# A change to a kernel

A Trainium2 kernel in raw Bass. Each change is traced through the code before it is run; then its result is given, and at the end why.

## The inputs

From the reference program:

~~~python
D_MODEL = 1024
BATCH = 1
SEQ = 256
DEPTH = 1
DEC_BATCH = 8
DEC_SEQ = 8
PAST_LEN = 1024
PAGE_SIZE = 128
GLA_HEADS = 4
GLA_DK = D_MODEL // 2 // GLA_HEADS
GLA_DV = D_MODEL // GLA_HEADS
GLA_LOWRANK = 16
GLA_GATE_NORM = 16.0
GLA_CHUNK = 16
MOBA_HEADS = 8
MOBA_HD = 64
MOBA_BLOCK = 256
MOBA_TOPK = 3
MOBA_QCHUNK = 16
ROPE_THETA = 10000.0
N_EXPERTS = 32
TOP_K = 4
D_FF = D_MODEL
SWIGLU_LIMIT = 7.0
SWIGLU_ALPHA = 1.702
MOE_BLOCK = 128
EPS = 1e-6
GLA_KW = GLA_HEADS * GLA_DK
GLA_VW = GLA_HEADS * GLA_DV
MOBA_W = MOBA_HEADS * MOBA_HD
IN_SPLITS = (GLA_KW, GLA_KW, GLA_VW, GLA_VW, GLA_LOWRANK, MOBA_W, MOBA_W, MOBA_W, D_MODEL, D_MODEL)
IN_WIDTH = 2 * GLA_KW + 2 * GLA_VW + GLA_LOWRANK + 3 * MOBA_W + 2 * D_MODEL
kernel_name = 'hybrid_gla_moba_moe_decode_step'
_drawn_inputs = setup_inputs
def setup_inputs(seed: int = 0) -> dict:
    key = jax.random.key(seed)
    ks = jax.random.split(key, 32)
    n_pages = PAST_LEN // PAGE_SIZE
    n_used = DEC_BATCH * n_pages
    n_pool = n_used + (n_used + 3) // 4
    def nrm(k, shape, scale):
        return jax.random.normal(k, shape, jnp.float32) * scale
    D = D_MODEL
    return {
        'x_prompt': nrm(ks[0], (BATCH, SEQ, D), 1.0),
        'x_sample': nrm(ks[1], (DEC_BATCH, DEC_SEQ, D), 1.0),
        'cache_k': nrm(ks[2], (DEPTH, n_pool, PAGE_SIZE, MOBA_HEADS, MOBA_HD), 1.0),
        'cache_v': nrm(ks[3], (DEPTH, n_pool, PAGE_SIZE, MOBA_HEADS, MOBA_HD), 1.0),
        'state_gla': nrm(ks[4], (DEPTH, DEC_BATCH, GLA_HEADS, GLA_DK, GLA_DV), 1.0),
        'page_table': jax.random.permutation(ks[5], n_pool)[:n_used].reshape(DEC_BATCH, n_pages).astype(jnp.int32),
        'c_prompt': nrm(ks[6], (BATCH, D), 1.0),
        'c_sample': nrm(ks[7], (DEC_BATCH, D), 1.0),
        'w_ada': nrm(ks[8], (DEPTH, D, 6 * D), D ** -0.5),
        'b_ada': nrm(ks[9], (DEPTH, 6 * D), 0.01),
        'g_norm1': 1.0 + nrm(ks[10], (DEPTH, D), 0.02),
        'w_in': nrm(ks[11], (DEPTH, D, IN_WIDTH), D ** -0.5),
        'w_gla_a2': nrm(ks[12], (DEPTH, GLA_LOWRANK, GLA_KW), GLA_LOWRANK ** -0.5),
        'b_gla_a2': nrm(ks[13], (DEPTH, GLA_KW), 0.1),
        'g_gla_head': 1.0 + nrm(ks[14], (DEPTH, GLA_DV), 0.02),
        'w_proj_gla': nrm(ks[15], (DEPTH, GLA_VW, D), GLA_VW ** -0.5),
        'w_proj_moba': nrm(ks[16], (DEPTH, MOBA_W, D), MOBA_W ** -0.5),
        'w_out': nrm(ks[17], (DEPTH, D, D), D ** -0.5),
        'g_norm2': 1.0 + nrm(ks[18], (DEPTH, D), 0.02),
        'w_router': nrm(ks[19], (DEPTH, D, N_EXPERTS), D ** -0.5),
        'b_router': nrm(ks[20], (DEPTH, N_EXPERTS), 0.01),
        'w_gate_up': nrm(ks[21], (DEPTH, N_EXPERTS, D, 2 * D_FF), D ** -0.5),
        'b_gate_up': nrm(ks[22], (DEPTH, N_EXPERTS, 2 * D_FF), 0.01),
        'w_down': nrm(ks[23], (DEPTH, N_EXPERTS, D_FF, D), D_FF ** -0.5),
        'b_down': nrm(ks[24], (DEPTH, N_EXPERTS, D), 0.01),
        'g_final': 1.0 + nrm(ks[25], (D,), 0.02),
    }
def setup_inputs(seed=0):
    import zlib
    import numpy as np
    out = dict(_drawn_inputs(seed))
    spreads = {}
    factors = {'g_norm1': 2.721,
     'g_gla_head': 3.607,
     'b_gate_up': 38.225,
     'b_down': 55.177,
     'g_final': 7.639,
     'g_norm2': 3.526,
     'b_router': 6.247}
    for name, (base, spread) in spreads.items():
        noise = np.random.default_rng([zlib.crc32(name.encode()), seed]).standard_normal(out[name].shape)
        drawn = base * np.exp(spread * noise) if base else spread * noise
        out[name] = __import__('jax').numpy.asarray(drawn.astype(out[name].dtype))
    for name, factor in factors.items():
        out[name] = (out[name] * factor).astype(out[name].dtype)
    return out
~~~

## The kernel

This version passes the check below. Parts that the changes do not touch are left out, as marked.

~~~python
from contextlib import ExitStack
import concourse.bass as bass
from concourse import mybir
F32 = mybir.dt.float32
I32 = mybir.dt.int32
U32 = mybir.dt.uint32
ACT = mybir.ActivationFunctionType
ALU = mybir.AluOpType
AX = mybir.AxisListType.X
P = 128
D = 1024
KD = D // P
NP_TOK, NB, LS = 256, 8, 8
NS_TOK = NB * LS
T = NP_TOK + NS_TOK
# ... lines 16 to 18 left out
MH, HD = 8, 64
PAIRS = MH // 2
PAGE, NPAGES = 128, 8
BLOCK = 256
NBLK = PAGE * NPAGES // BLOCK
# ... lines 24 to 36 left out
SLOT = 4096
RING = 6
PRE = 4
# ... lines 40 to 50 left out
def constants():
# ... lines 52 to 58 left out
    for j, w in enumerate(LEVELS):
# ... lines 60 to 65 left out
    for b in range(NB):
# ... lines 67 to 69 left out
    for t, (t0, n) in enumerate(TILES):
# ... lines 71 to 85 left out
class Steps:
    def __init__(self, engine, sem):
        self.engine, self.sem, self.fixed, self.local, self.loop, self.per = engine, sem, 0, 0, None, 0
    def link(self, ins):
        ins.then_inc(self.sem, 1)
        self.local += 1
        done = self.fixed + self.local
        self.engine.wait_ge(self.sem, done if self.loop is None else self.loop * self.per + done)
    def enter(self, loop, per):
        self.fixed, self.local, self.loop, self.per = self.fixed + self.local, 0, loop, per
    def leave(self, times):
        assert self.local == self.per, (self.local, self.per)
        self.fixed, self.local, self.loop = self.fixed + times * self.per, 0, None
def decoder_layer(nc, x_prompt, x_sample, cache_k, cache_v, state_gla, page_table, c_prompt, c_sample,
                  w_ada, b_ada, g_norm1, w_in, w_gla_a2, b_gla_a2, g_gla_head, w_proj_gla, w_proj_moba,
                  w_out, g_norm2, w_router, b_router, w_gate_up, b_gate_up, w_down, b_down, g_final, consts,
                  y_prompt, y_sample, k_prompt, v_prompt, gla_prompt, k_sample, v_sample, gla_sample):
    with ExitStack() as ctx:
        def sb(name, shape, dt=F32):
            return ctx.enter_context(nc.sbuf_tensor(name, shape, dt))
        def sem(name):
            return ctx.enter_context(nc.semaphore(name))
        h2_rows = nc.dram_tensor("h2_rows", [T, D], F32, kind="Internal").ap()
        ring = sb("ring", [P, RING, SLOT])
        mem = sb("mem", [P, NMEM])
        late = ring[:, PRE:RING, :].rearrange("p a b -> p (a b)")
        def part(base, at, *dims):
            n = 1
            for d in dims:
                n *= d
            v = base[:, at:at + n]
            if len(dims) == 2:
                v = v.rearrange("p (a b) -> p a b", b=dims[1])
            if len(dims) == 3:
                v = v.rearrange("p (a b c) -> p a b c", b=dims[1], c=dims[2])
            return v
        cst = mem[:, 0:NCST]
        def const(name):
            a, n = CST[name]
            return mem[:, a:a + n]
        ident, ones = const("ident"), const("ones")
        o = NCST
        xT = part(mem, o, KD, T)
        hT = part(mem, o + 2560, KD, T)
        grT = part(mem, o + 5120, KD, T)
# ... lines 131 to 137 stand in the diff
        oTg = part(mem, o + 10752, KD, T)
        mqT = part(mem, o + 13312, PAIRS, T)
        mkT = part(mem, o + 14592, PAIRS, T)
        mv_tok = part(mem, o + 15872, 3, MH * HD)
        g0 = o + 17408
        state = part(mem, g0, GH, DV)
        o_tok = part(mem, g0 + 1024, D)
        q32, k32, q64, k64 = (part(mem, g0 + 3072 + 1024 * j, GH, NP_TOK) for j in range(4))
        q128 = part(mem, g0 + 2048, GH, NP_TOK)
        k128 = part(late, 5120, GH, NP_TOK)
        k_tok = part(late, 6144, 2, GH * DK)
        raw = part(mem, g0 + 3072, MH * HD)
        km = part(mem, g0 + 3072, 2, 8, DK)
        qm = part(late, 5120, 2, 8, NS_TOK)
# ... lines 152 to 156 left out
        kTs = part(mem, g0, PAIRS, PAGE * NPAGES)
# ... lines 158 to 160 left out
        qs = part(mem, g0 + 6336, PAIRS, 32)
# ... lines 162 to 247 left out
        ptab = sb("ptab", [P, NB * NPAGES], I32)
        ps = ctx.enter_context(nc.psum_tensor("ps", [P, 8, 512], F32))
        land = [sem(f"land{i}") for i in range(RING)]
        slot_used = sem("slot_used")
        s0_used = sem("s0_used")
        cst_in, vec_in, c_in, x_in_s, wsm_in, pt_in = (sem(n) for n in ("cst_in", "vec_in", "c_in", "x_land", "wsm_in", "pt_in"))
        dve_step, act_step, eps_sb = sem("dve_step"), sem("act_step"), sem("eps_sb")
        vecT_ps, vecT_sb, c_exp, c_silu, cT_ps, cT_sb = (sem(n) for n in ("vecT_ps", "vecT_sb", "c_exp", "c_silu", "cT_ps", "cT_sb"))
        xT_ps, xT_sb, sq_sb, ss_ps = (sem(n) for n in ("xT_ps", "xT_sb", "sq_sb", "ss_ps"))
        ada_ps, mod_rows, modT_ps, mod_done = (sem(n) for n in ("ada_ps", "mod_rows", "modT_ps", "mod_done"))
        hp_sb, h_done, hs_done, rms_sb = sem("hp_sb"), sem("h_done"), sem("hs_done"), sem("rms_sb")
        fm_ps, fm_sb, gr_sb, tm_ps, tm_sb = (sem(n) for n in ("fm_ps", "fm_sb", "gr_sb", "tm_ps", "tm_sb"))
        gla_d, gla_a, q128_sb = sem("gla_d"), sem("gla_a"), sem("q128_sb")
        kt_ps, kt_sb, km_sb, qm_sb, att_ps, att_sb, d_ps, s_new, o_part = (
            sem(n) for n in ("kt_ps", "kt_sb", "km_sb", "qm_sb", "att_ps", "att_sb", "d_ps", "s_new", "o_part"))
        o_sq, o_norm, ot_ps, ot_sb = (sem(n) for n in ("o_sq", "o_norm", "ot_ps", "ot_sb"))
        ms_ps, ms_max, ms_exp, mt_ps, mt_sb, mo_ps, mo_sb, mot_ps, mot_sb = (
            sem(n) for n in ("ms_ps", "ms_max", "ms_exp", "mt_ps", "mt_sb", "mo_ps", "mo_sb", "mot_ps", "mot_sb"))
        q_sb, kt2_ps, kt2_sb, cs_ps, cs_max, cs_exp, cp_ps, cp_a, cp_d, co_ps, co_sb, cot_ps, cot_sb = (
            sem(n) for n in ("q_sb", "kt2_ps", "kt2_sb", "cs_ps", "cs_max", "cs_exp", "cp_ps", "cp_a", "cp_d",
                             "co_ps", "co_sb", "cot_ps", "cot_sb"))
        pj_ps, pj_sb, sq2_sb, ss2_ps, rt_ps, h2t_ps, h2t_sb, h2_out = (
            sem(n) for n in ("pj_ps", "pj_sb", "sq2_sb", "ss2_ps", "rt_ps", "h2t_ps", "h2t_sb", "h2_out"))
        asg_in, lgf_ps, lgf_sb, picked, rank_ps, hot_sb, slots_ps, g_max, g_exp, ix_done, route_done = (
            sem(n) for n in ("asg_in", "lgf_ps", "lgf_sb", "picked", "rank_ps", "hot_sb", "slots_ps", "g_max", "g_exp",
                             "ix_done", "route_done"))
        v_land = [sem("v_land0"), sem("v_land1")]
        x_land = [sem("xg_land0"), sem("xg_land1")]
        b_land = [sem("b_land0"), sem("b_land1")]
        ix_sb, xe_ps, xe_sb, glu_sb, sig_sb, act_sb, at_ps, at_sb, y_sb = (
            sem(n) for n in ("ix_sb", "xe_ps", "xe_sb", "glu_sb", "sig_sb", "act_sb", "at_ps", "at_sb", "y_sb"))
        dve_moe, zero_sb, gfin_in, gate_x_sb, hot2_sb, gsl_ps, gsl_sb = (
            sem(n) for n in ("dve_moe", "zero_sb", "gfin_in", "gate_x_sb", "hot2_sb", "gsl_ps", "gsl_sb"))
# ... lines 281 to 299 stand in the diff
        for n in range(N_PRE):
            pages = N_CACHE <= n < N_PROJ
            if pages and (n - N_CACHE) % 2:
                continue
            total[n % PRE] += 16 * (NPAGES if pages else 1)
            landed[n] = total[n % PRE]
        land0 = total + [0, 0]
        used = {}
        for n, (g, q) in ada_of.items():
            used[n] = (ada_ps, 4 * g + q + 1)
        for j in range(4):
            used[N_BA + j] = (fm_ps, 33 + 4 * j)
        used[N_GQ], used[N_GK] = (fm_ps, 5), (fm_ps, 9)
        for c in range(5):
            used[N_TM[c]] = (tm_ps, 3 * c + 3)
        used[N_GR[0]], used[N_GR[1]] = (fm_ps, 17), (fm_ps, 21)
        for half in range(2):
# ... lines 317 to 323 stand in the diff
        def wait_item(eng, n):
            eng.wait_ge(land[n % PRE], landed[n])
        k_pages = cache_k[0].rearrange("n s h d -> n s (h d)")
        v_pages = cache_v[0].rearrange("n s h d -> n s (h d)")
        block = ctx.enter_context(nc.Block())
        @block.sync
        def _(sp):
            sp.dma_start(cst, consts).then_inc(cst_in, 16)
            sp.dma_start(craw[0:1, :], c_prompt).then_inc(c_in, 16)
            sp.dma_start(craw[1:9, :], c_sample).then_inc(c_in, 16)
            for vec, at, n in ((b_ada, V_BADA, 48), (g_norm1, V_G1, 8), (g_norm2, V_G2, 8), (b_gla_a2, V_BA2, 4), (g_gla_head, V_GH, 2)):
                sp.dma_start(vraw[at:at + n, :], vec[0].rearrange("(a b) -> a b", b=P)).then_inc(vec_in, 16)
            sp.dma_start(x_tok[:, 0:2, :], x_prompt[0].rearrange("(a p) d -> p a d", p=P)).then_inc(x_in_s, 16)
# ... lines 337 to 342 left out
            def load(n):
                if n >= PRE:
                    sp.wait_ge(*used[n - PRE])
                if n in w2d:
                    w, c0 = w2d[n]
                    sp.dma_start(item(n), w[:, c0:c0 + 512].rearrange("(k p) n -> p k n", p=P)).then_inc(land[n % PRE], 16)
                elif n in ada_of:
                    g, q = ada_of[n]
                    sp.dma_start(ring[:, n % PRE, :].rearrange("p (k n) -> p k n", k=2),
                                 w_ada[0, 2 * P * q:2 * P * (q + 1), 2048 * g:2048 * (g + 1)].rearrange("(k p) n -> p k n", p=P)).then_inc(land[n % PRE], 16)
                elif n in (N_S0, N_S0 + 1):
                    b = 4 * (n - N_S0)
                    sp.dma_start(ring[:, n % PRE, :].rearrange("p (b n) -> p b n", n=DV),
                                 state_gla[0, b:b + 4].rearrange("b h k v -> k (b h) v")).then_inc(land[n % PRE], 16)
                else:
                    sp.dma_start(ring[:, n % PRE, :].rearrange("p (k n) -> p k n", n=D),
                                 w_proj_moba[0].rearrange("(k p) n -> p k n", p=P)).then_inc(land[n % PRE], 16)
# ... lines 360 to 364 left out
            load(N_S0 - 1)
            sp.wait_ge(tm_sb, 15)
            sp.dma_start(v_prompt[0, 0].rearrange("(a p) h d -> p a (h d)", p=P), mv_tok[:, 0:2, :]).then_inc(v_out, 16)
            sp.dma_start(v_sample[0].rearrange("b l h d -> (b l) (h d)"), mv_tok[0:64, 2, :]).then_inc(v_out, 16)
            for n in range(N_S0, N_S0 + PRE):
                load(n)
            sp.wait_ge(s_new, 2 * GH)
            sp.dma_start(gla_prompt[0, 0].rearrange("h k v -> k h v"), state).then_inc(gs_out, 16)
            for half in range(2):
                sp.wait_ge(s_new, 2 * GH + 8 * GH)
                n = N_S0 + half
                sp.dma_start(gla_sample[0, 4 * half:4 * half + 4].rearrange("b h k v -> k (b h) v"),
                             ring[:, n % PRE, :].rearrange("p (b n) -> p b n", n=DV)).then_inc(s0_used, 16)
# ... lines 378 to 383 stand in the diff
                for j in range(NPAGES):
                    page = sp.value_load(ptab[0:1, bass.ds(b * NPAGES + j, 1)], min_val=0, max_val=cache_k.shape[1] - 1)
                    sp.dma_start(item(n)[:, j, :], k_pages[bass.ds(page, 1)].rearrange("o s n -> s (o n)")).then_inc(land[n % PRE], 16)
            for b in range(2):
                sp.wait_ge(*used[N_CACHE + 2 * b - PRE])
                key_pages(b, b)
            with sp.Fori(1, NB // 2) as i:
                for par in range(2):
                    b = i * 2 + par
                    sp.wait_ge(kt2_ps, b * 8 - 8)
                    sp.sem_inc(turns, 1)
                    key_pages(b, par)
            for n in range(N_PROJ, N_PRE):
                load(n)
            def expert_slot(e, s):
                if s < PRE:
                    sp.dma_start(ring[:, s, :].rearrange("p (k n) -> p k n", k=2),
                                 w_gate_up[0, bass.ds(e, 1), 2 * P * s:2 * P * (s + 1), :].rearrange("o (k p) n -> p (o k) n", p=P)).then_inc(land[s], 16)
                else:
                    k = s - PRE
                    sp.dma_start(ring[:, s, :].rearrange("p (k n) -> p k n", k=4),
                                 w_down[0, bass.ds(e, 1), 4 * P * k:4 * P * (k + 1), :].rearrange("o (k p) n -> p (o k) n", p=P)).then_inc(land[s], 16)
# ... lines 406 to 414 stand in the diff
                sp.wait_ge(h2t_sb, 2 * t + 2)
                sp.dma_start(h2_rows[t0:t0 + n, :], h2_tok[0:n, t, :]).then_inc(h2_out, 16)
            sp.wait_ge(hs_done, 2)
            sp.wait_ge(h_done, 2 * KD)
            expert_slot(0, PRE)
            expert_slot(0, PRE + 1)
            sp.wait_ge(zero_sb, 2)
            expert_bias(0, 0)
            expert_bias(1, 1)
            def expert_loads(e):
                for s in range(RING):
                    sp.wait_ge(slot_used, e * RING + (s + 1 - RING))
                    expert_slot(e, s)
            expert_loads(1)
            with sp.Fori(1, NE // 2) as i:
# ... lines 430 to 436 left out
            with sp.If(n_extra > 0):
                with sp.Fori(0, NX) as i:
                    with sp.If(i < n_extra):
# ... lines 440 to 442 left out
                        for s in range(RING):
                            expert_slot(e, s)
# ... lines 445 to 457 left out
        def _(pe):
# ... lines 459 to 465 left out
            for k in range(KD):
                if k >= 3:
                    pe.wait_ge(xT_sb, k - 2)
                for t, (t0, n) in enumerate(TILES):
# ... lines 470 to 479 left out
            def ada(g, q):
# ... lines 481 to 485 left out
                w = ring[:, N_ADA[g][q] % PRE, :].rearrange("p (k n) -> p k n", k=2)
# ... lines 487 to 511 left out
            def fm_item(n0, it):
                wait_item(pe, it)
                for m in range(4):
                    fm(n0 + m, item(it)[:, :, m * P:(m + 1) * P])
# ... lines 516 to 524 left out
            for c in range(5):
                wait_item(pe, N_TM[c])
                for t, (t0, n) in enumerate(TILES):
# ... lines 528 to 548 left out
            for j in range(8):
                which, p = divmod(j, 4)
                fm_free(21 + j)
                for t, (t0, n) in enumerate(TILES):
                    last = tr(ps[:, (21 + j) % 3, t0:t0 + n], rot[0:n, which, t, p * P:(p + 1) * P], n)
# ... lines 554 to 559 left out
            for t, (t0, n) in enumerate(TILES):
# ... lines 561 to 563 left out
            def att_scores(u):
# ... lines 565 to 568 left out
                for j, (kk, qq) in enumerate(((ekT, eqT), (elT, e0T), (k32, q32), (k64, q64))):
# ... lines 570 to 586 left out
            def o_transposes(t):
                n = TILES[t][1]
                pe.wait_ge(o_norm, GH * (t + 1))
                if t:
                    pe.wait_ge(ot_sb, t)
# ... lines 592 to 602 left out
            for h in range(GH):
# ... lines 604 to 617 left out
                def delta(c):
                    pe.wait_ge(s_new, max(2 * GH, x0 + c - 2))
                    if h == 0 and c == 2:
                        pe.wait_ge(ot_sb, 2)
# ... lines 622 to 624 left out
                for c in range(8):
                    prior = ring[:, (N_S0 + c // 4) % PRE, ((c % 4) * GH + h) * DV:((c % 4) * GH + h + 1) * DV]
# ... lines 627 to 631 left out
            pe.wait_ge(ot_sb, 3)
            def gate_job(n):
                it, m = N_BA + (n - 29) // 4, (n - 29) % 4
                wait_item(pe, it)
                if n >= 31:
                    pe.wait_ge(fm_sb, n - 1)
                for k in range(KD):
                    last = mm(ps[:, n % 2, 0:T], item(it)[:, k, m * P:(m + 1) * P], hT[:, k, :], start=k == 0, stop=k == KD - 1)
                last.then_inc(fm_ps, 1)
            def prompt_scores(h):
# ... lines 642 to 644 left out
                bank = 2 + h % 2
                mm(ps[:, bank, 0:128], mqT[q0:q0 + HD, p, 0:128], mkT[q0:q0 + HD, p, 0:128], start=True, stop=True)
                mm(ps[:, bank, 128:384], mqT[q0:q0 + HD, p, 128:256], mkT[q0:q0 + HD, p, 0:256], start=True, stop=True).then_inc(ms_ps, 1)
# ... lines 648 to 654 left out
            def prompt_values(h):
# ... lines 656 to 658 left out
                bank, hs = 6 + h % 2, slice(h * HD, (h + 1) * HD)
                mm(ps[:, bank, 0:HD], ptp[:, h % 2, 0:P], mv_tok[:, 0, hs], start=True, stop=True)
                mm(ps[:, bank, HD:2 * HD], ptp[:, h % 2, P:2 * P], mv_tok[:, 0, hs], start=True, stop=False)
                mm(ps[:, bank, HD:2 * HD], ptp[:, h % 2, 2 * P:3 * P], mv_tok[:, 1, hs], start=False, stop=True).then_inc(mo_ps, 1)
# ... lines 663 to 670 left out
            pe.wait_ge(mo_sb, MH)
            for p in range(PAIRS):
                for t in range(2):
                    last = tr(ps[:, 4 + p // 2, (p % 2) * 256 + t * P:(p % 2) * 256 + (t + 1) * P], om_tok[:, t, p * P:(p + 1) * P])
            last.then_inc(mot_ps, 1)
            pe.wait_ge(mot_sb, 2)
            pe.wait_ge(fm_sb, 45)
            def probs_copied(n):
                pe.wait_ge(cp_a, n)
                pe.wait_ge(cp_d, n)
            def cache_keys(b, half, par):
                nk = N_CACHE + 2 * par
                pe.wait_ge(land[nk % PRE], half * (16 * NPAGES) + landed[nk])
                for jj in range(2 * PAIRS):
# ... lines 685 to 690 stand in the diff
            def cache_scores(b):
                pe.wait_ge(kt2_sb, b * 8 + 8)
                pe.wait_ge(q_sb, b + 1)
                for f in range(2):
                    for p in range(PAIRS):
                        mm(ps[32 * p:32 * p + 32, 4 + f, :], qs[:, p, :], kTs[:, p, 512 * f:512 * f + 512], start=True, stop=True)
                for p in range(PAIRS):
                    last = mm(ps[32 * p:32 * p + 32, 6, 0:NS_TOK], qs[:, p, :], mkT[:, p, NP_TOK:T], start=True, stop=True)
                last.then_inc(cs_ps, 1)
            def cache_probs(b, keys_before):
                pe.wait_ge(kt2_sb, keys_before)
                pe.wait_ge(cs_exp, b + 1)
                for j in range(NPAGES):
                    last = tr(ps[:, j // 4, (j % 4) * P:(j % 4 + 1) * P], pex[:, j * P:(j + 1) * P])
                last = tr(ps[0:NS_TOK, 2, 0:P], pex[:, PAGE * NPAGES:])
                last.then_inc(cp_ps, 1)
            def cache_values(b, half, par):
                nv = N_CACHE + 2 * par + 1
                pe.wait_ge(v_land[par], (half + 1) * (16 * NPAGES))
                for j in range(NPAGES + 1):
                    for p in range(PAIRS):
                        if j < NPAGES:
                            last = mm(ps[32 * p:32 * p + 32, 7, 0:P], pts[:, j, 32 * p:32 * p + 32], item(nv)[:, j, p * P:(p + 1) * P],
                                      start=j == 0, stop=False)
                        else:
                            last = mm(ps[32 * p:32 * p + 32, 7, 0:P], pto[:, 32 * p:32 * p + 32],
                                      mv_tok[:, 2, p * P:(p + 1) * P], start=False, stop=True)
                last.then_inc(co_ps, 1)
            def cache_out(b):
                pe.wait_ge(co_sb, b + 1)
                tr(ps[:, 7, 0:P], osm).then_inc(cot_ps, 1)
            def square_sum(k):
                pe.wait_ge(sq2_sb, k + 1)
                last = mm(ps[:, 4, 0:T], ones, sq[:, k, :], start=k == 0, stop=k == KD - 1)
                if k == KD - 1:
# ... lines 726 to 743 stand in the diff
            cache_scores(0)
            cache_keys(1, 0, 1)
# ... lines 746 to 774 stand in the diff
            square_sum(6)
            square_sum(7)
            pe.wait_ge(hs_done, 2)
            for a in range(2):
                for j in range(4):
                    pe.wait_ge(h_done, KD + 4 * a + j + 1)
                    last = mm(ps[32 * j:32 * j + 32, 5, 0:T], w_rt[:, 4 * a + j, :], hT[:, 4 * a + j, :], start=a == 0, stop=a == 1)
            last.then_inc(lgf_ps, 1)
            pe.wait_ge(lgf_sb, 1)
            for t, (t0, n) in enumerate(TILES):
                last = mm(ps[0:n, 6, NE * t:NE * t + NE], lg_f[:, t0:t0 + n], const("stack"), start=True, stop=True)
            last.then_inc(rt_ps, 1)
            for t, (t0, n) in enumerate(TILES):
# ... lines 788 to 820 left out
            def xe_transposes(par, gathered):
                pe.wait_ge(x_land[par], gathered)
                pe.sem_inc(turns, 1)
# ... lines 824 to 831 left out
            def gate_up(par, n, weights):
                pe.wait_ge(xe_sb, n + 1)
                for s in range(PRE):
                    pe.wait_ge(land[s], weights + land0[s])
                    w = ring[:, s, :].rearrange("p (k n) -> p k n", k=2)
# ... lines 837 to 841 left out
            def down(par, n, weights, copied):
# ... lines 843 to 850 left out
                for s in range(2):
                    pe.wait_ge(land[PRE + s], weights)
                    w = ring[:, PRE + s, :].rearrange("p (k n) -> p k n", k=4)
# ... lines 854 to 857 left out
            def combine(par, t, bank, done):
                t0, n = TILES[t]
                for f in range(2):
                    rows = slice(64 * f, 64 * f + 64)
                    last = mm(ps[0:n, bank + f, :], spread[par][rows, t0:t0 + n], y_out[par][rows, :], start=True, stop=True)
                last.then_inc(done, 1)
            def expert(par, n, turn):
# ... lines 865 to 872 left out
                pe.sem_inc(turns, 1)
# ... lines 874 to 900 left out
            with pe.Fori(0, NE // 2 - 2) as i:
# ... lines 902 to 915 left out
            with pe.If(n_extra > 0):
                with pe.Fori(0, NX) as i:
                    with pe.If(i < n_extra):
# ... lines 919 to 930 left out
                        pe.sem_inc(turns, 1)
# ... lines 932 to 940 left out
        def _(act):
# ... lines 942 to 956 left out
            for n in range(13):
                act.wait_ge(fm_ps, n + 1)
                bank = ps[:, n % 3, 0:T]
                if n == 0:
                    a.copy(gaT[0:16, :], bank[0:16, :]).then_inc(fm_sb, 1)
                elif n < 5:
                    a.copy(gqT[:, n - 1, :], bank).then_inc(fm_sb, 1)
                elif n < 9:
                    a.copy(gkT[:, n - 5, :], bank).then_inc(fm_sb, 1)
                else:
                    h = n - 9
                    a.activation(elT[:, h, :], bank, ACT.Identity, bias=vT[:, V_BA2 + h:V_BA2 + h + 1]).then_inc(fm_sb, 1)
# ... lines 969 to 982 left out
            for n in range(21, 29):
                act.wait_ge(fm_ps, n + 1)
                which, p = divmod(n - 21, 4)
                a.copy((mqT, mkT)[which][:, p, :], ps[:, n % 3, 0:T]).then_inc(fm_sb, 1)
# ... lines 987 to 989 left out
            for t, (t0, n) in enumerate(TILES):
# ... lines 991 to 1002 left out
            for h in range(MH):
# ... lines 1004 to 1010 left out
                for t, (c0, c1) in enumerate(((0, P), (P, 3 * P))):
                    last = a.activation(e[:, c0:c1], x[:, c0:c1], ACT.Exp, scale=HD ** -0.5, bias=colB[:, 2 * (h % 2) + t:2 * (h % 2) + t + 1],
# ... lines 1013 to 1020 left out
            for f in range(2):
                a.copy(oTm[:, 2 * f:2 * f + 2, 0:NP_TOK], ps[:, 4 + f, :].rearrange("p (a b) -> p a b", b=NP_TOK)).then_inc(mot_sb, 1)
            def cache_keys(b):
                for jj in range(8):
                    act.wait_ge(kt2_ps, b * 8 + jj + 1)
                    f = jj % 2
                    a.copy(kTs[:, jj // 2, 512 * f:512 * f + 512], ps[:, jj % 4, :]).then_inc(kt2_sb, 1)
            def cache_exp(b):
                act.wait_ge(cs_max, b + 1)
                for j in range(NBLK + 1):
                    c0, c1 = (BLOCK * j, BLOCK * (j + 1)) if j < NBLK else (PAGE * NPAGES, PAGE * NPAGES + NS_TOK)
                    src = ps[:, 4 + j // 2, (j % 2) * BLOCK:(j % 2 + 1) * BLOCK] if j < NBLK else tmp[:, 0:NS_TOK]
                    last = a.activation(pex[:, c0:c1], src, ACT.Exp, scale=HD ** -0.5, bias=colB[:, j:j + 1], accum_out=colC[:, j:j + 1])
# ... lines 1034 to 1038 left out
            with act.Fori(0, NB - 1) as b:
                cache_keys(b + 1)
                cache_exp(b)
            cache_exp(NB - 1)
# ... lines 1043 to 1053 left out
            for t, (t0, n) in enumerate(TILES):
# ... lines 1055 to 1078 left out
            with act.Fori(0, NE // 2 - 1) as i:
# ... lines 1080 to 1091 left out
            with act.If(n_extra > 0):
                with act.Fori(0, NX) as i:
# ... lines 1094 to 1099 left out
            for t in range(3):
                n = TILES[t][1]
                act.wait_ge(x3_sb[t], 1)
                a.activation(ring[0:n, 3 + t, 0:D], x_res[0:n, t, :], ACT.Square, accum_out=ssq[0:n, t:t + 1]).then_inc(rms3_sb[t], 1)
# ... lines 1104 to 1106 left out
        def _(dve):
            v = nc.vector
            st = Steps(dve, dve_step)
            link = st.link
# ... lines 1111 to 1127 left out
            def modulation(g):
# ... lines 1129 to 1132 left out
                for j in range(4):
                    src = ps[:, 7, :].rearrange("p (c r) -> p c r", c=4)[:, :, 32 * j:32 * j + 9]
                    add = vT[:, V_BADA + 16 * g + 4 * j:V_BADA + 16 * g + 4 * j + 4, None].to_broadcast([P, 4, 9])
                    last = v.tensor_tensor(modT[:, 2 * g + j // 2, 4 * (j % 2):4 * (j % 2) + 4, :], src, add, ALU.add)
# ... lines 1137 to 1139 left out
            def modulated(shift):
                hs = hT[:, :, NP_TOK:T].rearrange("p k (b l) -> p k b l", l=LS)
                link(v.tensor_tensor(hT[:, :, NP_TOK:T], xT[:, :, NP_TOK:T], rstd[:, None, NP_TOK:T].to_broadcast([P, KD, NS_TOK]), ALU.mult))
                link(v.tensor_tensor(hs, hs, s1[:, :, 1:9, None].to_broadcast([P, KD, NB, LS]), ALU.mult))
                v.tensor_tensor(hs, hs, modT[:, shift, :, 1:9, None].to_broadcast([P, KD, NB, LS]), ALU.add).then_inc(hs_done, 1)
# ... lines 1145 to 1150 left out
            def chunks(x, which):
                if which == 0:
# ... lines 1153 to 1160 left out
            def level(w, q, k, e, q2, k2):
                for src, dst, mine, other in ((q, q2, 1, 0), (k, k2, 0, 1)):
                    if dst is None:
                        continue
                    for h in range(GH):
                        x, y = (z[:, h, 0:NP_TOK].rearrange("p (c a l) -> p a c l", a=2, l=w) for z in (src, dst))
# ... lines 1167 to 1212 left out
            for n in range(15):
# ... lines 1214 to 1216 left out
                bank = ps[0:rows, 3 + t, :]
                if t == 2:
# ... lines 1219 to 1221 left out
                    if c in (2, 3):
                        link(last)
                        bank = raw[0:rows, :]
                    else:
                        last.then_inc(tm_sb, 1)
                elif c < 2:
                    v.tensor_copy(v_tok[0:rows, t, 512 * c:512 * c + 512], bank).then_inc(tm_sb, 1)
                elif c == 4:
                    v.tensor_copy(mv_tok[0:rows, t, :], bank).then_inc(tm_sb, 1)
                if 2 <= c < 4:
                    x = bank.rearrange("p (h a d) -> p h a d", a=2, d=HD // 2)
# ... lines 1233 to 1279 left out
            def gated(t):
                t0, n = TILES[t]
                dve.wait_ge(ot_ps, t + 1)
                for f in range(2):
                    for j in range(2):
                        src = ps[:, 2 if f else 7, 0:4 * n].rearrange("p (h j n) -> p j h n", j=2, n=n)[:, j]
                        gr = grT[:, 4 * f:4 * f + 4, t0:t0 + n].rearrange("p (h j) n -> p j h n", j=2)[:, j]
                        to = oTg[:, 4 * f:4 * f + 4, t0:t0 + n].rearrange("p (h j) n -> p j h n", j=2)[:, j]
                        last = v.scalar_tensor_tensor(to, src, vT[:, V_GH + j:V_GH + j + 1], gr, ALU.mult, ALU.mult)
                last.then_inc(ot_sb, 1)
# ... lines 1290 to 1312 left out
            for h in range(GH):
# ... lines 1314 to 1321 left out
                for c in range(8):
# ... lines 1323 to 1328 left out
                    s0 = ring[:, (N_S0 + c // 4) % PRE, ((c % 4) * GH + h) * DV:((c % 4) * GH + h + 1) * DV]
# ... lines 1330 to 1355 left out
            def queries(b):
                for hh in range(2):
                    rows = slice(64 * hh, 64 * hh + 64)
                    last = v.tensor_copy(qs[rows, :, 8 * hh:8 * hh + 8], mqT[rows, :, bass.ds(b * LS + NP_TOK, LS)])
                last.then_inc(q_sb, 1)
            def cache_max(b):
                dve.wait_ge(cs_ps, b + 1)
                sc = ps[:, 4:6, :].rearrange("p a (b c) -> p a b c", c=BLOCK)
                gsum4 = colA[:, 0:4]
                v.tensor_reduce(gsum4.rearrange("p (a b) -> p a b", b=2), sc, AX, ALU.add)
                v.tensor_reduce(colD[:, 0:4].rearrange("p (a b) -> p a b", b=2), sc, AX, ALU.max)
                link(v.tensor_tensor(tmp[:, 0:NS_TOK], ps[:, 6, 0:NS_TOK], const("own")[:, bass.ds(b * NS_TOK, NS_TOK)], ALU.add))
                v.tensor_reduce(colD[:, 4:5], tmp[:, 0:NS_TOK], AX, ALU.max)
                mine = gsum4[:, :, None].to_broadcast([P, 4, 4])
                other = gsum4[:, None, :].to_broadcast([P, 4, 4])
                w = tmp[:, 64:80].rearrange("p (a b) -> p a b", b=4)
                w2 = tmp[:, 80:96].rearrange("p (a b) -> p a b", b=4)
                tri = const("tri").rearrange("p (a b) -> p a b", b=4)
                v.tensor_tensor(w, other, mine, ALU.is_gt)
                link(v.tensor_tensor(w2, other, mine, ALU.is_equal))
                link(v.tensor_tensor(w2, w2, tri, ALU.mult))
                link(v.tensor_tensor(w, w, w2, ALU.add))
                link(v.tensor_reduce(colA[:, 4:8], w, AX, ALU.add))
                link(v.tensor_scalar(colA[:, 8:12], colA[:, 4:8], 3.0, NEG, ALU.is_ge, ALU.mult))
                link(v.tensor_tensor(colD[:, 0:4], colD[:, 0:4], colA[:, 8:12], ALU.add))
                link(v.tensor_reduce(colD[:, 5:6], colD[:, 0:5], AX, ALU.max))
                link(v.tensor_scalar(colB[:, 4:5], colD[:, 5:6], -HD ** -0.5, None, ALU.mult))
                v.tensor_scalar(colB[:, 0:4], colA[:, 8:12], colB[:, 4:5], None, ALU.add).then_inc(cs_max, 1)
            def cache_probs(b):
                dve.wait_ge(cs_exp, b + 1)
                link(v.tensor_reduce(colD[:, 8:9], colC[:, 0:5], AX, ALU.add))
                link(v.reciprocal(colD[:, 9:10], colD[:, 8:9]))
                dve.wait_ge(cp_ps, b + 1)
                v.tensor_copy(pts[:, 4:8, :], ps[:, 1, :].rearrange("p (a b) -> p a b", b=P)).then_inc(cp_d, 1)
            def cache_scale(b):
                dve.wait_ge(co_ps, b + 1)
                v.tensor_scalar(osm, ps[:, 7, 0:P], colD[:, 9:10], None, ALU.mult).then_inc(co_sb, 1)
            def cache_out(b):
                dve.wait_ge(cot_ps, b + 1)
                for hh in range(2):
                    rows = slice(64 * hh, 64 * hh + 64)
                    src = ps[rows, 7, 0:P].rearrange("p (a r) -> p a r", r=32)[:, :, 8 * hh:8 * hh + 8]
                    last = v.tensor_copy(oTm[rows, :, bass.ds(b * LS + NP_TOK, LS)], src)
                last.then_inc(cot_sb, 1)
# ... lines 1400 to 1406 stand in the diff
                    link(v.tensor_tensor(bbT[:, m, :], bank, bbT[:, m, :], ALU.mult))
                    v.tensor_tensor(hT[:, m, :], baT[:, m, :], bbT[:, m, :], ALU.add).then_inc(pj_sb, 1)
                else:
                    v.scalar_tensor_tensor(xT[:, m, 0:NP_TOK], bank[:, 0:NP_TOK], modT[:, 2, m, 0:1], xT[:, m, 0:NP_TOK], ALU.mult, ALU.add)
                    w = tmp[:, 0:NS_TOK].rearrange("p (b l) -> p b l", l=LS)
                    link(v.tensor_tensor(w, bank[:, NP_TOK:T].rearrange("p (b l) -> p b l", l=LS),
                                         modT[:, 2, m, 1:9, None].to_broadcast([P, NB, LS]), ALU.mult))
                    v.tensor_tensor(xT[:, m, NP_TOK:T], xT[:, m, NP_TOK:T], tmp[:, 0:NS_TOK], ALU.add).then_inc(pj_sb, 1)
                    dve.wait_ge(pj_sb, n + 1)
                    v.tensor_tensor(sq[:, m, :], xT[:, m, :], xT[:, m, :], ALU.mult).then_inc(sq2_sb, 1)
            queries(0)
# ... lines 1418 to 1440 stand in the diff
            modulated(3)
            dve.wait_ge(asg_in, 1)
            v.tensor_copy(asgf, asg[:])
            v.tensor_copy(gate_x.rearrange("p k (b l) -> p k b l", l=LS), modT[:, 5, :, 1:9, None].to_broadcast([P, KD, NB, LS])).then_inc(gate_x_sb, 1)
            link(v.memset(lg, 0.0))
            dve.wait_ge(rt_ps, 1)
            for t, (t0, n) in enumerate(TILES):
                last = v.tensor_tensor(lg[0:n, t, :], ps[0:n, 6, NE * t:NE * t + NE], b_rt[0:n, :], ALU.add)
            link(last)
            for t in range(3):
                last = v.max(top[:, t, :], lg[:, t, :])
            link(last)
            for t in range(3):
# ... lines 1454 to 1467 left out
            for t, (t0, n) in enumerate(TILES):
# ... lines 1469 to 1507 left out
            for t, (t0, n) in enumerate(TILES):
                last = v.reciprocal(gsum[0:n, t:t + 1], gsum[0:n, t:t + 1])
            link(last)
            for t, (t0, n) in enumerate(TILES):
# ... lines 1512 to 1518 left out
            def activated(n):
                dve.wait_ge(slot_used, n * RING + PRE)
# ... lines 1521 to 1532 left out
            def summed(t, bank):
                n = TILES[t][1]
                g = (gate_s if t == 2 else gate_p)[0:n, :]
                return (v.tensor_tensor(y_gated[0:n, :].rearrange("p (f d) -> p f d", f=2), ps[0:n, bank:bank + 2, :],
                                        g.rearrange("p (f d) -> p f d", f=2), ALU.mult),
                        lambda: v.tensor_tensor(x_res[0:n, t, :], x_res[0:n, t, :], y_gated[0:n, :], ALU.add))
            def add_rows(t, bank, tiles):
                dve.wait_ge(comb_ps, tiles + 1)
                dve.wait_ge(sum_sb, tiles)
                first, second = summed(t, bank)
# ... lines 1543 to 1561 left out
            with dve.Fori(0, NE // 2 - 1) as i:
# ... lines 1563 to 1573 left out
            with dve.If(n_extra > 0):
                with dve.Fori(0, NX) as i:
                    with dve.If(i < n_extra):
# ... lines 1577 to 1584 left out
                        dve.sem_inc(turns, 1)
# ... lines 1586 to 1602 left out
        def _(pool):
# ... lines 1604 to 1611 left out
            for b in range(2):
                pool.wait_ge(*used[N_CACHE + 2 * b + 1 - PRE])
                value_pages(b, b)
            with pool.Fori(1, NB // 2) as i:
                for par in range(2):
                    b = i * 2 + par
                    pool.wait_ge(co_ps, b - 1)
                    pool.sem_inc(turns, 1)
                    value_pages(b, par)
            pool.wait_ge(pj_sb, 24)
# ... lines 1622 to 1628 left out
            def gather(par, col, turn):
                g.tensor_copy(tok_col[0:BT, par:par + 1], tok_ix[0:BT, bass.ds(col, 1)]).then_inc(ix_sb, 1)
                pool.wait_ge(ix_sb, turn)
                pool.sem_inc(turns, 1)
# ... lines 1633 to 1637 left out
            with pool.Fori(0, NE // 2) as i:
# ... lines 1639 to 1646 left out
            with pool.If(n_extra > 0):
                with pool.Fori(0, NX) as i:
# ... lines 1649 to 1653 left out
_INS = ['x_prompt', 'x_sample', 'cache_k', 'cache_v', 'state_gla', 'page_table', 'c_prompt', 'c_sample',
        'w_ada', 'b_ada', 'g_norm1', 'w_in', 'w_gla_a2', 'b_gla_a2', 'g_gla_head', 'w_proj_gla', 'w_proj_moba',
        'w_out', 'g_norm2', 'w_router', 'b_router', 'w_gate_up', 'b_gate_up', 'w_down', 'b_down', 'g_final']
_OUTS = [(1, 256, 1024), (8, 8, 1024), (1, 1, 256, 8, 64), (1, 1, 256, 8, 64), (1, 1, 4, 128, 256),
         (1, 8, 8, 8, 64), (1, 8, 8, 8, 64), (1, 8, 4, 128, 256)]
def kernel(**inputs):
# ... lines 1660 to 1666 left out
    args += [nc.dram_tensor(f"out_{i}", shape, F32, kind="ExternalOutput").ap() for i, shape in enumerate(_OUTS)]
# ... lines 1668 to 1670 left out
~~~

## The check

Each version is built for the chip and then run in the instruction-level simulator with its race detector on. The run must end, and the outputs must be finite and agree with the reference within bounds. A version can fail by a data race, a semaphore race, a deadlock, NaN or inf, wrong values, a read of memory that it has not written, or a refusal by the build. The simulator fills memory that was never written with NaN and refuses most reads of bytes that still belong to an earlier tile.

## Change 1, to the kernel above

~~~diff
--- before.py
+++ after.py
@@ -131,7 +131,8 @@
         sq = grT
         v_tok = part(mem, o + 7680, 3, D)
         x_tok = v_tok
-        oTm = part(mem, o + 7680, PAIRS, T)
+        aux = part(mem, o + 5120, KD, 512)
+        oTm = part(mem, o + 9472, PAIRS, T)
         h2_tok = v_tok
         gqT = part(mem, o + 10752, GH, T)
         gkT = part(mem, o + 12032, GH, T)
@@ -281,19 +282,19 @@
         spread_sb, comb_ps, gated_sb, sum_sb, last_ps, last_sb = (
             sem(n) for n in ("spread_sb", "comb_ps", "gated_sb", "sum_sb", "last_ps", "last_sb"))
         x3_sb, rms3_sb, rinv_sb, out_sb = ([sem(f"{w}{t}") for t in range(3)] for w in ("x3_sb", "rms3_sb", "rinv_sb", "out_sb"))
-        turns = sem("turns")
+        turns, aux_in = sem("turns"), sem("aux_in")
         k_out, v_out, gs_out, y_stored = (sem(n) for n in ("k_out", "v_out", "gs_out", "y_stored"))
         N_ADA = [[0, 1, 2, 3], [7, 9, 11, 13], [15, 17, 19, 20]]
         N_GQ, N_GK, N_TM, N_GR = 4, 5, (6, 8, 10, 12, 14), (16, 18)
         N_S0, N_BA, N_CACHE, N_PROJ = 21, 23, 27, 43
-        N_PRE = 48
+        N_PRE = 47
         w_in2 = w_in[0]
         w2d = {N_GQ: (w_in2, C_GQ), N_GK: (w_in2, C_GK)}
         for c, c0 in enumerate((C_GV, C_GV + 512, C_MQ, C_MK, C_MV)):
             w2d[N_TM[c]] = (w_in2, c0)
         for c in range(2):
             w2d[N_GR[c]], w2d[N_BA + c], w2d[N_BA + 2 + c] = (w_in2, C_GR + 512 * c), (w_in2, C_BA + 512 * c), (w_in2, C_BB + 512 * c)
-        for n, w, c0 in ((N_PROJ, w_proj_gla, 0), (N_PROJ + 1, w_proj_gla, 512), (N_PROJ + 3, w_out, 0), (N_PROJ + 4, w_out, 512)):
+        for n, w, c0 in ((N_PROJ, w_proj_gla, 512), (N_PROJ + 2, w_out, 0), (N_PROJ + 3, w_out, 512)):
             w2d[n] = (w[0], c0)
         ada_of = {N_ADA[g][q]: (g, q) for g in range(3) for q in range(4)}
         landed, total = {}, [0] * PRE
@@ -317,7 +318,7 @@
             used[N_S0 + half] = (s0_used, 16 * (half + 1))
         for b in range(NB):
             used[N_CACHE + 2 * b], used[N_CACHE + 2 * b + 1] = (kt2_ps, 8 * b + 8), (co_ps, b + 1)
-        for j, jobs in enumerate((4, 8, 16, 20, 24)):
+        for j, jobs in enumerate((8, 16, 20, 24)):
             used[N_PROJ + j] = (pj_ps, jobs)
         def item(n):
             return ring[:, n % PRE, :].rearrange("p (a b) -> p a b", b=512)
@@ -378,6 +379,8 @@
                 sp.wait_ge(s0_used, 16 * (half + 1))
             for n in range(N_S0 + PRE, N_CACHE):
                 load(n)
+            sp.wait_ge(ot_sb, 3)
+            sp.dma_start(aux, w_proj_gla[0][:, 0:512].rearrange("(k p) n -> p k n", p=P)).then_inc(aux_in, 16)
             sp.wait_ge(pt_in, 16)
             def key_pages(b, par):
                 n = N_CACHE + 2 * par
@@ -406,9 +409,9 @@
             def expert_bias(e, par):
                 sp.dma_start(bias[par][0:1, 0:2 * D], b_gate_up[0, bass.ds(e, 1), :]).then_inc(b_land[par], 16)
                 sp.dma_start(bias[par][0:1, 2 * D:3 * D], b_down[0, bass.ds(e, 1), :]).then_inc(b_land[par], 16)
-            for s in range(PRE):
-                sp.wait_ge(*used[N_PRE - PRE + s])
-                expert_slot(0, s)
+            for n in range(N_PRE - PRE, N_PRE):
+                sp.wait_ge(*used[n])
+                expert_slot(0, n % PRE)
             sp.wait_ge(cot_sb, NB + 1)
             sp.dma_start(gfin, g_final.rearrange("(o d) -> o d", o=1).to_broadcast([P, D])).then_inc(gfin_in, 16)
             for t, (t0, n) in enumerate(TILES):
@@ -685,6 +688,8 @@
                     p, f = divmod(jj, 2)
                     if jj >= 4:
                         pe.wait_ge(kt2_sb, b * 8 + jj - 3)
+                    if jj == 3 and 2 <= b <= 5:
+                        pe.wait_ge(pj_sb, b - 1)
                     for q in range(4):
                         last = tr(ps[:, jj % 4, q * P:(q + 1) * P], item(nk)[:, 4 * f + q, p * P:(p + 1) * P])
                     last.then_inc(kt2_ps, 1)
@@ -726,18 +731,22 @@
                     last.then_inc(ss2_ps, 1)
             def project(n):
                 which, m = divmod(n, KD)
-                it = N_PROJ + (m // 4 if which == 0 else 2 if which == 1 else 3 + m // 4)
-                wait_item(pe, it)
+                it = N_PROJ + (0 if which == 0 else 1 if which == 1 else 2 + m // 4)
+                if n < 4:
+                    pe.wait_ge(aux_in, 16)
+                else:
+                    wait_item(pe, it)
                 if n >= 4:
                     pe.wait_ge(pj_sb, n - 3)
                 if n == 16:
                     pe.wait_ge(pj_sb, 16)
                 kc = PAIRS if which == 1 else KD
-                w = ring[:, it % PRE, :].rearrange("p (k n) -> p k n", k=kc)
+                w = aux if n < 4 else ring[:, it % PRE, :].rearrange("p (k n) -> p k n", k=kc)
                 src = (oTg, oTm, hT)[which]
+                bank = ps[:, 3, 0:T] if n < 4 else ps[:, n % 4, 0:T]
                 c0 = m * P if which == 1 else (m % 4) * P
                 for k in range(kc):
-                    last = mm(ps[:, n % 4, 0:T], w[:, k, c0:c0 + P], src[:, k, :], start=k == 0, stop=k == kc - 1)
+                    last = mm(bank, w[:, k, c0:c0 + P], src[:, k, :], start=k == 0, stop=k == kc - 1)
                 last.then_inc(pj_ps, 1)
             pe.sem_inc(cot_sb, 1)
             cache_keys(0, 0, 0)
@@ -746,29 +755,30 @@
             cache_probs(0, 15)
             def cache_turn(b, half, par):
                 cache_scores(b)
+                if b <= 4:
+                    project(b - 1)
                 probs_copied(b)
                 cache_keys(b + 1, half + par, 1 - par)
                 pe.wait_ge(cot_sb, b)
                 cache_values(b - 1, half + par - 1, 1 - par)
                 cache_probs(b, b * 8 + 15)
                 cache_out(b - 1)
-            with pe.Fori(0, NB // 2 - 1) as i:
-                for sub in range(2):
-                    cache_turn(i * 2 + 1 + sub, i + sub, 1 - sub)
+            for b in range(1, NB - 1):
+                cache_turn(b, b // 2, b % 2)
             cache_scores(NB - 1)
             probs_copied(NB - 1)
-            for n in range(4):
+            for n in range(4, 8):
                 project(n)
             pe.wait_ge(cot_sb, NB - 1)
             cache_values(NB - 2, NB // 2 - 1, 0)
-            pe.wait_ge(pj_sb, 4)
+            pe.wait_ge(pj_sb, 8)
             cache_probs(NB - 1, NB * 8)
             cache_out(NB - 2)
             probs_copied(NB)
             pe.wait_ge(cot_sb, NB)
             cache_values(NB - 1, NB // 2 - 1, 1)
             cache_out(NB - 1)
-            for n in range(4, 24):
+            for n in range(8, 24):
                 project(n)
                 if n > 17:
                     square_sum(n - 18)
@@ -1400,7 +1410,7 @@
             def projected(n):
                 which, m = divmod(n, KD)
                 dve.wait_ge(pj_ps, n + 1)
-                bank = ps[:, n % 4, 0:T]
+                bank = ps[:, 3, 0:T] if n < 4 else ps[:, n % 4, 0:T]
                 if which == 0:
                     v.tensor_tensor(baT[:, m, :], bank, baT[:, m, :], ALU.mult).then_inc(pj_sb, 1)
                 elif which == 1:
@@ -1418,23 +1428,23 @@
             cache_max(0)
             queries(1)
             cache_probs(0)
-            with dve.Fori(0, NB - 2) as i:
-                st.enter(i, 11)
-                cache_max(i + 1)
-                queries(i + 2)
-                cache_scale(i)
-                cache_probs(i + 1)
-                cache_out(i)
-            st.leave(NB - 2)
+            for b in range(1, NB - 1):
+                cache_max(b)
+                if b <= 4:
+                    projected(b - 1)
+                queries(b + 1)
+                cache_scale(b - 1)
+                cache_probs(b)
+                cache_out(b - 1)
             cache_max(NB - 1)
-            for n in range(4):
+            for n in range(4, 8):
                 projected(n)
             cache_scale(NB - 2)
             cache_probs(NB - 1)
             cache_out(NB - 2)
             cache_scale(NB - 1)
             cache_out(NB - 1)
-            for n in range(4, 24):
+            for n in range(8, 24):
                 projected(n)
             scale_gain(V_G2, 4)
             inverse_rms(rms_sb, 2)
~~~

### Trace

1. The hunks in order.
- Views: `aux` is new at `o + 5120` (KD x 512 words); `oTm` moves from `o + 7680` to `o + 9472`.
- Names: semaphore `aux_in` is added; `N_PRE` goes from 48 to 47; `w2d` loses the first half of `w_proj_gla`, and the projection items shift.
- `used` for items 43 to 46 becomes `pj_ps` 8, 16, 20, 24.
- SP: a wait on `ot_sb` 3 and one DMA into `aux`.
- SP: the first expert's slots are filled in item order.
- PE `cache_keys`: a wait on `pj_sb` at `jj == 3`.
- PE `project`: jobs 0 to 3 read `aux` and write bank 3; item numbers change.
- PE `cache_turn`: the loop is unrolled, with `project(b - 1)` for b up to 4; the tail does jobs 4 to 7, then 8 to 23.
- DVE `projected`: bank 3 for n < 4.
- DVE cache loop: unrolled, with `projected(b - 1)` inside.

2. Extents. `grT` holds words 5120 to 7680, `v_tok` holds 7680 to 10752, and `oTg` starts at 10752. `aux` covers 5120 to 9216. `oTm` is 4 * 320 = 1280 words, 9472 to 10752. The two are disjoint from each other and from `oTg`. No memory grows. The omitted views (among lines 152 to 247, with `baT`, `bbT`, `ptp`, `om_tok`) could alias words 5120 to 9216 or 9472 to 10752; their lines are left out, so this stays open.

3. Does the `aux` DMA overwrite live bytes? `gated(t)` reads `grT` and its last op does `then_inc(ot_sb, 1)`; SP waits for `ot_sb` 3, so all three tiles are read. The aux part of `v_tok` is tile 0 and half of tile 1, prompt values. Their PE matmuls precede the output transposes that `gated` waits for through `ot_ps`. The Trainium skill's PSUM page states that matmuls start and complete in program order, so those reads are over. The exact matmul lines are left out.

4. Does the moved `oTm` collide with sample values in `v_tok` tile 2 (9728 to 10752)? Its first writer is ACT's copy after the prompt attention, from banks 4 and 5, filled by transposes that end in `last.then_inc(mot_ps, 1)`. PE issues those after its whole GLA section, so the sample reads are complete. The DVE `cache_out` writes come later. `h2_tok` shares these bytes and is written only after the projections, which have read `oTm` by job 15. `sq` is written from `projected(16)`, long after jobs 0 to 3 read `aux`; `pj_ps` orders that.

5. Shapes of `aux`. The source `w_proj_gla[0][:, 0:512]` viewed as p k n is 128 x 8 x 512, and so is the destination. `project(n)` for n < 4 takes `w[:, k, m*128 : m*128+128]`, columns 0 to 511. Correct weights, waited for by `pe.wait_ge(aux_in, 16)`, one DMA giving 16.

6. Items. 43 is `w_proj_gla` from column 512 (slot 3), 44 falls to the `else` of `load` and gets `w_proj_moba` (slot 0), 45 and 46 are `w_out` (slots 1 and 2). `project` uses 43 for jobs 4 to 7, 44 for 8 to 15, 45 for 16 to 19, 46 for 20 to 23. `(m % 4) * P` picks the right columns. The `used` counts 8, 16, 20, 24 match the last readers.

7. Slot reuse. `load(43)` waits for `used[39]`, `kt2_ps` 56: keys of batch 6. `load(44)` waits for `used[40]`, `co_ps` 7. `load(45)` waits for `kt2_ps` 64, `load(46)` for `co_ps` 8. Each names the slot's last tenant. `landed` and `land0` come from the same loop over `range(N_PRE)`, so the removed slot-3 item leaves both totals consistent. Expert slots now go 3, 0, 1, 2, each after its own item; `gate_up` waits per slot with `land0[s]`.

8. Could load order deadlock? Jobs 4 to 7 need item 43, which needs only keys of batch 6, issued by PE in turn 5. SP's earlier wait is `kt2_ps` 48 for keys of batch 7, also met. `load(44)` blocks on `co_ps` 7, which `cache_values(6)` gives after jobs 4 to 7; those need no later item. The new SP wait on `ot_sb` 3 stands after loads 25 and 26, so all gate weights are issued, and `ot_sb` does not depend on a key page. No cycle.

9. Parity of the unrolled turns. Old: b = 2i+1+sub, half = i+sub, par = 1-sub. b=1: (0, 1); b=2: (1, 0); b=3: (1, 1); b=6: (3, 0). New `b // 2, b % 2` gives the same. All `b` are now Python integers, so `2 <= b <= 5` and `if b <= 4` are decided at build time.

10. Is bank 3 free when `project(b - 1)` writes it? The `kt2_sb` wait in `cache_probs(b - 1, ...)` counts only 7 of 8 key copies. But `cache_scores(b)` precedes it and does `pe.wait_ge(kt2_sb, b * 8 + 8)`: at b=1 that is 16, all copies. Closed before the write.

11. Is it read before PE rewrites it? In turn b, keys of b+1 reach `jj == 3` and wait for `pj_sb` b. b=1: keys(2) wait 1; b=4: keys(5) wait 4. The DVE increments come from `projected(b - 1)`. Jobs `jj` 0 to 2 use banks 0 to 2 and do not touch it. Keys 6 and 7 have no pending projection.

12. Does DVE reach `projected(b - 1)`? It stands after `cache_max(b)`, whose `cs_ps` b+1 PE raises in `cache_scores(b)`, before the project. The preceding `cache_out(b - 2)` was served in the former turn. PE's `probs_copied(b)` needs `cp_d` b, from `cache_probs(b - 1)` of the former DVE trip. `queries(b + 1)` overwrites `qs` only after `cache_max(b)` waited for the scores. No cycle.

13. The tail. Jobs 4 to 7 use banks 0 to 3. Banks 0 to 2 are free by `probs_copied(NB - 1)`, bank 3 by `kt2_sb` 64 in `cache_scores(7)`. `cache_probs(7)` follows `pe.wait_ge(pj_sb, 8)`. Job 8 on bank 0 follows `probs_copied(NB)`. Job 11 on bank 3 waits for `pj_sb` 8, covering job 7. DVE runs 4 to 7 between `cache_max(7)` and `cache_scale(6)`, matching PE.

14. Operands. `baT` comes from ACT; PE waited `pe.wait_ge(fm_sb, 45)` before the cache phase, and `pj_ps` carries that order to DVE. `baT[m]` is read again at job 8+m: its `pj_ps` implies PE saw `pj_sb` at least 5+m, so the DVE write had completed. `oTg` is complete at `ot_sb` 3.

15. `Steps`. `cache_max` has 9 links and `cache_probs` 2, 11 per trip as in the removed `enter(i, 11)`. With `loop` None the count continues from `fixed + local`. `projected(n)` for n < 8 adds no link. The removed `leave` has no remaining partner.

16. Weighing. No printed line gives a fault. The riskiest new access is the bank 3 projection between two key transposes; it is closed by `pe.wait_ge(kt2_sb, b * 8 + 8)` before and `pe.wait_ge(pj_sb, b - 1)` after. The remaining doubt is an unseen view over `aux` or the new `oTm`. The forecast is that the version passes.

Verdict before the run: it passes the check (chance of passing: 83 in 100).

### Result

The version failed with a data race.

~~~text
RaceCondition: Single-core race (core 0)
READ(mem) without proper synchronization with prior op WRITE(mem) which is DVE instruction #531, but this READ is only synchronized with DVE instructions through #530.
Prior Instruction I-5457 : DVE TensorCopy wait:S[cot_ps]>=8 out=[dt.float32@mem_set+12337:[[28248, 64], [320, 4], [1, 8]]] in=[dt.float32@ps_set+3584:[[4096, 64], [32, 4], [1, 8]]] 
Current Instruction I-2995 :  PE Matmult wait:S[pj_sb]>=5 out=[dt.float32@ps_set:[[4096, 128], [1, 320]]] in=[dt.float32@mem_set+12025:[[28248, 128], [1, 320]], dt.float32@ring_set:[[24576, 128], [1, 128]]] start_tensor_calc=True stop_tensor_calc=False tile_size=(128, 128) tile_position=(0, 0) 
~~~

## Trying a fix

The PE `Matmult` waiting for `pj_sb` 5 is job 8, the first reader of `oTm`. The DVE `TensorCopy` waiting for `cot_ps` 8 is the first copy of `cache_out(NB - 1)`: 12337 - 12025 = 312 = `NP_TOK` + 7 * `LS`, batch 7's columns. Before the change, `projected(4)` followed that copy on DVE, so `pj_sb` 5 covered it. The hunk `for n in range(4, 8):` moved `projected(4)` to `projected(7)` ahead of it, so `pj_sb` 5 to 8 no longer do. PE's `co_sb` wait reaches only `cache_scale`. PE must wait for the second copy's increment. PE's own `sem_inc` plus eight batches make `cot_sb` `NB + 1`. One wait before job 8 serves jobs 8 to 15; jobs 4 to 7 read only `oTg`.

~~~diff
--- before.py
+++ after.py
@@ -779,4 +779,5 @@
             cache_values(NB - 1, NB // 2 - 1, 1)
             cache_out(NB - 1)
+            pe.wait_ge(cot_sb, NB + 1)
             for n in range(8, 24):
                 project(n)
~~~

The count 9 is reached only after both copies of `cache_out(7)`, and PE's in-order queue carries that to every later read of `oTm`. No deadlock follows: PE has already issued the transpose behind `cot_ps` 8, and DVE reaches `cache_out(7)` without a job above 7. SP already waits for the same count. The remaining risk lies after job 8, where the first run stopped: left-out views over the moved regions and the reordered expert slots. Chance of passing: 88 in 100.

The patched version passed the check.

The pass confirms that the wait for `NB + 1` orders the reads of `oTm` behind both of batch 7's copies; the patched version was not run on a chip. It cures the fault and adds no more order than needed, since jobs 8 to 15 read every column of `oTm`. The change is kept whole, and no printed line shows another place to mend. The run met none of the forecast's later risks, and it tested no hunk alone.

## Why change 1 failed

The rule comes from the message and the code: a count on a semaphore that one engine raises orders only what that engine had done or waited for before the increment that reaches it. `pj_sb` protected `oTm` from batch 7's late copies only through DVE's program order, with no PE wait for `cot_sb` at `NB + 1`. A chip can be harmed (not run): the overview page of the Trainium skill says that engines run in parallel and synchronize only through semaphores, so stale columns can be multiplied.

The trace in hindsight. Step 13 left the gap. It cleared "Job 8 on bank 0 follows `probs_copied(NB)`", which concerns the output bank only, and never asked about the operand. Step 14 checked `baT` and `oTg` but skipped `oTm`, the source of jobs 8 to 15. Step 4 noted that "The DVE `cache_out` writes come later" and used this only to clear older bytes, never asking whether they precede the first reader.

The printed code showed it. `src = (oTg, oTm, hT)[which]` gives `oTm` for n = 8 to 15, and the wait there is `pe.wait_ge(pj_sb, n - 3)`. PE's last `cot_sb` wait in the failing version, `NB`, counts seven copied batches because of the initial `sem_inc`.

In step 16 "No printed line gives a fault" was false, and the forecast of a pass failed with it. The access it named as riskiest, bank 3, was not the fault, and neither was the doubt about unseen views.

To carry over. When jobs move earlier and their completion semaphore also gates later jobs, recheck each operand of those later jobs: the same wait value may no longer imply the other engine's write that used to precede it.
